# A change to a kernel

A Trainium2 kernel in Tile. Each change is traced through the code before it is run; then its result is given, and at the end why.

## The inputs

From the reference program:

~~~python
D_MODEL = 1024
BATCH = 1
SEQ = 256
DEPTH = 4
N_MIXERS = 3
D_INNER = D_MODEL
PLE_DIM = 256
CONV_WIDTH = 3
SSM_GROUP = 16
SSM_STATE = 64
SSM_GROUPS = D_INNER // SSM_GROUP
DT_MIN = 1e-3
DT_MAX = 1e-1
RWKV_HEAD = 64
RWKV_HEADS = D_INNER // RWKV_HEAD
DECAY_LORA = 64
ICLR_LORA = 64
RWKV_GN_EPS = 64e-5
LN_EPS = 1e-5
DN_ALPHA = (2 * DEPTH) ** 0.25
DN_BETA = (8 * DEPTH) ** -0.25
N_CONV = (DEPTH + 2) // 3
N_SSM = (DEPTH + 1) // 3
N_RWKV = DEPTH // 3
DEPTH_2 = 2
GRID_W = 64
CTX_LEN = 256
HEAD_DIM = 64
Q_BLOCK = 128
EPS = 1e-6
ROPE_THETA = 10000.0
D_FF = 2816
ADA_STD = 0.02
N_MOD = 9
A_HEADS = 8
A_KV_HEADS = 2
B_HEADS = 8
B_NOPE = 64
B_ROPE = 32
B_VDIM = 64
B_KV_RANK = 256
B_QK = B_NOPE + B_ROPE
C_HEADS = 8
C_DK = 64
C_DV = 64
C_CHUNK = 64
D_HEADS = 8
D_WIN_H = 8
D_WIN_W = 16
N_EVEN = (DEPTH_2 + 1) // 2
N_ODD = DEPTH_2 // 2
A_QW = A_HEADS * HEAD_DIM
A_KVW = A_KV_HEADS * HEAD_DIM
B_QW = B_HEADS * B_QK
AB_IN = A_QW + 2 * A_KVW + B_QW + B_KV_RANK + B_ROPE
def setup_inputs(seed=0):
    out = dict(first_inputs(seed))
    for name, value in second_inputs(seed + 1).items():
        if name != "x":
            out[name + "_2"] = value
    return out
def setup_inputs(seed=0):
    import zlib
    import numpy as np
    out = dict(_drawn_inputs(seed))
    spreads = {}
    factors = {'ssm_lam_re': 64.0,
     'ssm_lam_im': 64.0,
     'ssm_log_dt': 64.0,
     'ssm_b_re': 64.0,
     'ssm_b_im': 64.0,
     'ssm_c_re': 64.0,
     'ssm_c_im': 64.0,
     'ssm_w_glu': 3.661,
     'ssm_b_glu': 8.0,
     'rwkv_w1': 8.0,
     'rwkv_w2': 8.0,
     'rwkv_a0': 8.0,
     'rwkv_a1': 8.0,
     'rwkv_a2': 8.0,
     'rwkv_k_k': 8.0,
     'rwkv_k_a': 8.0,
     'rwkv_lnx_g': 8.0,
     'rwkv_lnx_b': 8.0,
     'ab_a_qn_2': 8.0,
     'ab_a_kn_2': 8.0,
     'ab_b_qn_2': 8.0,
     'ab_b_kn_2': 8.0,
     'ab_b_kvn_2': 8.0,
     'hgrn_lb_2': 5.909,
     'cd_c_gn_2': 5.783,
     'cd_d_qn_2': 8.0,
     'cd_d_kn_2': 8.0,
     'cd_d_rpb_2': 23.068}
    for name, (base, spread) in spreads.items():
        noise = np.random.default_rng([zlib.crc32(name.encode()), seed]).standard_normal(out[name].shape)
        drawn = base * np.exp(spread * noise) if base else spread * noise
        out[name] = jnp.asarray(drawn.astype(out[name].dtype))
    for name, factor in factors.items():
        out[name] = (out[name] * factor).astype(out[name].dtype)
    return out
~~~

## The kernel

This version passes the check below. Parts that the changes do not touch are left out, as marked.

~~~python
import itertools
from contextlib import ExitStack
import numpy as np
import concourse.bass as bass
import concourse.tile as tile
from concourse import mybir
F32 = mybir.dt.float32
F32R = mybir.dt.float32r
BF16 = mybir.dt.bfloat16
U8 = mybir.dt.uint8
AF = mybir.ActivationFunctionType
ALU = mybir.AluOpType
AX = mybir.AxisListType
PSUM = bass.MemoryType.PSUM
D = 1024
S = 256
NCH = D // 128
ALPHA = 8 ** 0.25
MAGIC = 12582912.0
TWO_PI = 6.2831853
# ... lines 21 to 31 left out
def blocks(tl, mt=1):
    n, k, _ = tl.shape
    t = tl.reshape(n // mt, mt, k // 128, 128, 128)
    return np.ascontiguousarray(t.transpose(0, 3, 2, 1, 4)).reshape(n // mt, 128, -1)
def wblocks(w, cols=None, mt=1):
    cols = range(0, w.shape[1], 128) if cols is None else cols
    return blocks(tiles_of(w, cols), mt)
def wsplit(w):
    h = w.shape[0] // 2
    b = np.stack([wblocks(w[:h], mt=2), wblocks(w[h:], mt=2)], axis=1)
    return np.ascontiguousarray(b).reshape(-1, 128, b.shape[-1])
def fcols(v):
    v = np.asarray(v)
    return v.reshape(-1, v.shape[-1] // 128, 128).transpose(2, 0, 1).reshape(128, -1)
def tok(x):
    return np.ascontiguousarray(x.T.reshape(-1, 128, x.shape[0]).transpose(1, 0, 2))
class Cols:
    def __init__(self):
        self.at, self.parts, self.n = {}, [], 0
    def add(self, name, a):
        a = np.asarray(a, np.float32)
        self.at[name] = self.n
        self.parts.append(a)
        self.n += a.shape[1]
    def array(self):
        return np.ascontiguousarray(np.concatenate(self.parts, axis=1))
def constants():
    groups = {}
    c = groups["base"] = Cols()
    c.add("ident", np.eye(128))
# ... lines 62 to 67 stand in the diff
    c = groups["rwkv"] = Cols()
    s_, t_ = np.arange(64)[:, None], np.arange(64)[None, :]
    strict, incl = (s_ < t_) * 1.0, (s_ <= t_) * 1.0
    c.add("p1mask", np.block([[strict, incl], [strict, incl]]))
    two = lambda m: np.kron(np.eye(2), m)
    c.add("ltmask", two(strict.T))
    c.add("eye", np.tile(np.eye(64), (2, 1)))
    for lv in range(6):
        b = 1 << lv
        m = (s_ // (2 * b) == t_ // (2 * b)) & (s_ // b % 2 == 0) & (t_ // b % 2 == 1)
        c.add(f"lv{lv}", np.tile(m * 1.0, (2, 1)))
    c.add("lvT0", two(((s_ == t_ + 1) & (s_ % 2 == 1)) * 1.0))
    c = groups["rwkv"]
    c.add("restart", np.broadcast_to((np.arange(S) % 64 != 0) * 1.0, (128, S)))
    c = groups["second"] = Cols()
# ... lines 83 to 85 left out
    ca, sa, ra = rope_head(64)
    cb, sb, rb = rope_head(32)
    c.add("cos_a", np.tile(ca.T, (2, 1)))
    c.add("sin_a", np.tile(sa.T, (2, 1)))
    c.add("rot_a", np.kron(np.eye(2), ra))
    full = lambda v, fill: np.concatenate([np.full((64, S), fill), v.T, np.full((32, S), fill)])
    c.add("cos_b", full(cb, 1.0))
# ... lines 93 to 101 left out
def rope_head(dim):
# ... lines 103 to 110 left out
    cc, sc = one(t % 64, dim // 2)
# ... lines 112 to 117 left out
    return np.concatenate([cr, cc], -1), np.concatenate([sr, sc], -1), m
def pack(inp):
# ... lines 120 to 124 left out
    order = [q * D + m * 128 for m in range(NCH) for q in (1, 2, 3, 0)]
# ... lines 126 to 132 left out
    st = lambda v: np.asarray(v).reshape(32, 128).T
# ... lines 134 to 136 left out
    p.add("lam_re", st(a["ssm_lam_re"][0]))
    p.add("lam_im", st(a["ssm_lam_im"][0]))
    p.add("log_dt", st(np.repeat(a["ssm_log_dt"][0][:, None], 64, 1)))
    p.add("ssm_d", fcols(a["ssm_d"][0]))
    p.add("b_glu", fcols(a["ssm_b_glu"][0]))
    bc = np.zeros((4, 128, 32, 32), np.float32)
    for e in range(2):
        for q, n in enumerate(("ssm_b_re", "ssm_b_im")):
            bc[q, e * 64:e * 64 + 64, :, e * 16:e * 16 + 16] = a[n][0, e::2].transpose(1, 0, 2)
        for q, n in enumerate(("ssm_c_re", "ssm_c_im")):
# ... lines 147 to 152 left out
    w1 = np.zeros((D, 256), np.float32)
# ... lines 154 to 161 left out
    o["cond"] = np.concatenate([a["c_2"], a["c_ctx_2"].reshape(1, D)])
    p.add("ada_b", fcols(a["ada_b_2"]))
    F = 2816
    for l in range(2):
        w = a["ada_w_2"][l]
        o[f"ada{l}"] = np.ascontiguousarray(w.T).reshape(72, 128, D)
        for h in range(2):
            w1, w3 = (tiles_of(a[n][l, h], range(0, F, 128)) for n in ("ffn_w1_2", "ffn_w3_2"))
            o[f"ffn_in{l}{h}"] = blocks(np.stack([w1, w3], axis=1).reshape(44, D, 128))
            w2 = a["ffn_w2_2"][l, h]
            for j, (r0, r1) in enumerate(FFN_PARTS):
# ... lines 173 to 175 left out
    z = lambda n: np.zeros((D, n), np.float32)
# ... lines 177 to 185 left out
    two = lambda v: np.tile(np.asarray(v).reshape(-1, 1), (2, 1))
# ... lines 187 to 195 left out
    row, col = t // 64, t % 64
    left = np.clip(col - 8, 0, 48)
    dr = row[None, :] - row[:, None] + 7
    dc = col[None, :] - col[:, None] + 15
    inside = (col[None, :] >= left[:, None]) & (col[None, :] < left[:, None] + 16)
# ... lines 201 to 203 left out
    for n, v in (("rwkv_lnx_g", fcols(a["rwkv_lnx_g"][0])), ("ln_g", fcols(a["ln_g"])), ("norm_g", fcols(a["norm_g_2"])), ("a_qn", two(a["ab_a_qn_2"][0])), ("a_kn", two(a["ab_a_kn_2"][0])),
                 ("b_qn", pad(a["ab_b_qn_2"][0])), ("b_kn", pad(a["ab_b_kn_2"][0])), ("c_gn", two(a["cd_c_gn_2"][0])), ("d_qn", two(a["cd_d_qn_2"][0])), ("d_kn", two(a["cd_d_kn_2"][0])),
# ... lines 206 to 213 left out
TABLES = dict(exp=(AF.Exp, AF.Tanh), sig=(AF.Tanh, AF.Sigmoid), ln=(AF.Ln, AF.Exp), trig=(AF.Sin,), gelu=(AF.Gelu_apprx_tanh, AF.Tanh), silu=(AF.Silu, AF.Tanh, AF.Sin))
BANKS = dict(mm=3, st=1, ca=2, cb=2)
class Stream:
# ... lines 217 to 229 left out
    def wants_shared(self):
        return isinstance(self.req, tuple) and self.req[0] in self.shared
# ... lines 232 to 235 left out
    def step(self):
        if not isinstance(self.req, tuple):
# ... lines 238 to 240 left out
        if shared and key in self.cache:
            w = self.cache.pop(key)
        else:
# ... lines 244 to 246 left out
            elif shared and self.keeps():
# ... lines 248 to 251 left out
def free_size(ap):
    n = 1
    for d in ap.shape[1:]:
        n *= d
    return n
class Model:
    def __init__(self):
        self.writes, self.used, self.rings = {}, {}, {}
    def box(self, ap):
        (ps, pn), *free = ap.ap
        p, f = divmod(ap.offset, ps) if ps else (0, ap.offset)
        return p, p + pn, f, f + 1 + sum((n - 1) * abs(k) for k, n in free)
# ... lines 264 to 276 left out
    def free(self, key, bufs):
# ... lines 278 to 285 left out
class Engine:
# ... lines 287 to 289 left out
    def place(self, ready, dur):
        for i, (s, e) in enumerate(self.gaps):
            start = max(s, ready)
            if start + dur <= e:
                self.gaps[i:i + 1] = [g for g in ((s, start), (start + dur, e)) if g[1] > g[0] + 0.05]
                return start + dur
        start = max(self.t, ready)
        if start > self.t + 0.05:
            self.gaps.append((self.t, start))
        self.t = start + dur
        return self.t
    def any_time(self, dur):
        now = self.net.now()
        self.gaps = [g for g in self.gaps if g[1] > now - EARLY]
        self.place(now - EARLY, dur)
    def __getattr__(self, name):
        f, net = getattr(self.eng, name), self.net
        def call(*args, **kw):
# ... lines 308 to 312 left out
            end = self.place(max(m.ready(v, self) for v in ins + outs), self.fixed + free_size(outs[0]) / self.rate)
# ... lines 314 to 318 left out
            return f(**kw)
        return call
class TensorE:
    def __init__(self, net):
        self.net, self.t = net, net.nc.tensor
    def count(self, dur, out, ins):
        net = self.net
        m = net.model
        net.idle += max([0.0] + [m.ready(v, self) - net.now() for v in ins + [out]])
        net.cost += dur
# ... lines 329 to 340 stand in the diff
        self.t.matmul(out, lhsT=lhsT, rhs=rhs, start=start, stop=stop)
    def transpose(self, out, in_, ident):
        self.count(0.11, out, [in_])
        self.t.transpose(out, in_, ident)
class Net:
    def __init__(self, tc, ap, pat, cat, es):
        self.tc, self.nc, self.ap, self.pat, self.cat = tc, tc.nc, ap, pat, cat
        nc = self.nc
        self.cost = self.idle = 0.0
        self.T = TensorE(self)
        self.V, self.A = Engine(self, nc.vector, 0.07, 960.0, 0.25), Engine(self, nc.scalar, 0.1, 1200.0, 0.15)
        self.model, self.end = Model(), 0.0
        self.const = self.pool(es, "const", 1)
        self.cs = {}
        self.pr = self.const.tile([128, ap["params"].shape[1]], F32, name="pr")
# ... lines 356 to 359 left out
        for i, e in enumerate((1e-5, 1e-6, 64e-5, MAGIC, 1.5707963)):
# ... lines 361 to 369 left out
        self.junk = self.few.tile([128, D], BF16, name="junk")
        self.side, self.next = None, 0.0
        self.pre = None
        self.parts, self.stage = [0, 0], ""
        self.sums = {}
# ... lines 375 to 385 left out
    def ps(self, pool="mm"):
        return self.model.alloc(self.psum[pool].tile([128, 512], F32, name="ps_" + pool), pool, BANKS[pool])
    def slot(self, i, shape, name, dt=F32):
        return self.model.alloc(self.slots.tile([128, *shape], dt, name=name, tag=f"s{i}"), i, 1)
    def pair(self, i, j, name):
        return tuple(self.slot(k, [NCH, S], f"{name}_{q}", F32R) for k, q in ((i, "hi"), (j, "lo")))
    def tmp(self, tag, n=S):
        b = 2 if tag in ("td", "te") else 3
        return self.model.alloc(self.t1.tile([128, n], F32, name=tag, bufs=b), tag, b)
    def big(self, name):
        self.second = self.model.alloc(self.const.tile([128, 2304], F32, name=name, tag="second"), "second", 1)
        return self.second
# ... lines 398 to 401 left out
    def consts(self, group, tile_=None):
        src = self.ap["const_" + group]
        self.cs[group] = self.const.tile([128, src.shape[1]], F32, name="cs_" + group) if tile_ is None else tile_
        self.nc.sync.dma_start(out=self.cs[group], in_=src)
    def c(self, name, n=128, off=0):
        g, k = self.cat[name]
        return self.cs[g][:, k + off:k + off + n]
    def p(self, name, off=0, n=1):
        k = self.pat[name] + off
        return self.pr[:, k:k + n]
    def act(self, out, in_, func, **kw):
        if func == AF.Ln and self.acts != "ln":
            self.tc.keep_in_program_order(self.A.preload_act_table_set("natural_log_exp_and_others"))
            self.acts = "ln"
            i = self.A.activation(out=out, in_=in_, func=func, **kw)
            self.tc.keep_in_program_order(i)
            return i
        if func not in TABLES.get(self.acts, ()):
            self.acts = next((n for n, t in TABLES.items() if func in t), self.acts)
        return self.A.activation(out=out, in_=in_, func=func, **kw)
# ... lines 422 to 439 left out
    def par(self, gens, width, last=None, most=3):
        todo, live = iter(gens), []
        last = [last, 0.0, None] if last else None
        while True:
            while len(live) < width and (not live or self.chains < most):
                g = next(todo, None)
                if g is None:
                    break
                live.append([g, 0.0, None])
                self.chains += 1
            both = live + ([last] if last else [])
            if not both:
                return
            c = next((c for c in both if c[1] <= self.now()), None)
            if c is None:
                yield Until(max(min(c[1] for c in both), self.now() + 0.01))
                continue
            self.end = self.now()
            try:
                y = c[0].send(c[2])
            except StopIteration:
                if c is last:
                    last = None
                else:
                    live.remove(c)
                    self.chains -= 1
                continue
            c[2] = None
            if isinstance(y, tuple):
                c[2] = yield y
            else:
                c[1] = y if isinstance(y, Until) else self.end
    def get(self, req):
# ... lines 473 to 482 left out
        nc.scalar.activation(out=hi[:, :n], in_=w[:, :n], func=AF.Copy)
# ... lines 484 to 488 left out
    def split(self, x, hi, lo):
        self.A.activation(out=hi, in_=x, func=AF.Copy)
        self.V.tensor_tensor(out=lo, in0=x, in1=hi.bitcast(F32), op=ALU.subtract)
    def mm3(self, out, w, x, m=0, k0=0, start=True, stop=True):
        T = self.T
        if not isinstance(w, tuple):
            for k in range(w.shape[1]):
                T.matmul(out, lhsT=w[:, k, m * 128:(m + 1) * 128], rhs=x[:, k0 + k], start=start and k == 0, stop=stop and k == w.shape[1] - 1)
            return
        (wh, wl), (xh, xl) = w, x
        kc = wh.shape[1]
# ... lines 500 to 505 left out
    def mm3g(self, out, w, x, m=0):
        n = (w[0] if isinstance(w, tuple) else w).shape[1]
        f = lambda t, k: t[:, k:min(k + PIECE, n)]
        for k in range(0, n, PIECE):
            if k and self.fine:
                yield Until(self.now())
            part = tuple(f(t, k) for t in w) if isinstance(w, tuple) else f(w, k)
            self.mm3(out, part, x, m, k, k == 0, k + PIECE >= n)
    def mm3t(self, out, x, w, t0, k0=0, start=True, stop=True):
        T = self.T
        (wh, wl), (xh, xl) = w, x
        kc = wh.shape[1]
# ... lines 518 to 523 left out
        return self.slot(slots[0], [NCH, S], what) if name in RAW else self.pair(*slots, what)
    def put(self, dst, k, tmp, f):
        if isinstance(dst, tuple):
            f(tmp)
            self.split(tmp, dst[0][:, k], dst[1][:, k])
        else:
            f(dst[:, k])
    def linear(self, name, x, take, kc=8, mt=1, tiles=None):
        n = self.ap[name].shape[0]
# ... lines 533 to 540 left out
    def bsum(self, lhsT, src, nch, n=S):
        ps = self.ps(min(("st", "mm"), key=lambda n: max(self.model.free(n, BANKS[n]) + 0.1, self.now())))
# ... lines 543 to 545 left out
    def rsqrt(self, ms, eps, scale=1.0):
        V = self.V
        y, t = self.tmp("tc"), self.tmp("tc")
        self.act(y, ms, AF.Ln, bias=self.fixed[eps] if eps else 0.0, scale=scale)
        self.act(y, y, AF.Exp, scale=-0.5)
        self.A.activation(out=t, in_=y, func=AF.Square)
        V.scalar_tensor_tensor(out=t, in0=ms, scalar=eps / scale, in1=t, op0=ALU.add, op1=ALU.mult)
        V.scalar_tensor_tensor(out=y, in0=t, scalar=3.0 / scale, in1=y, op0=ALU.subtract, op1=ALU.mult)
# ... lines 554 to 562 left out
        self.A.activation(out=t[:, k], in_=x, func=AF.Square)
    def load_x(self):
        x = self.xp.tile([128, NCH, S], F32, name="x")
        hi, lo = self.pair(0, 1, "x0")
        for h in range(4):
            s = slice(2 * h, 2 * h + 2)
# ... lines 569 to 578 left out
    def conv(self, X, j):
# ... lines 580 to 582 left out
        st = {}
        def take(t, ps):
            m, q = divmod(t, 4)
            if q == 0:
                st["cg"] = self.tmp("ta")
                self.A.activation(out=st["cg"], in_=ps, func=AF.Copy)
            elif q == 1:
                u = self.tmp("tb", S + 2)
                nc.gpsimd.memset(u[:, 0:2], 0.0)
                self.V.tensor_tensor(out=u[:, 2:], in0=st["cg"], in1=ps, op=ALU.mult)
                c = st["c"] = self.tmp("ta")
                k = lambda i: self.p("conv_k", (j * 3 + i) * NCH + m)
                self.A.activation(out=c, in_=u[:, 0:S], func=AF.Copy, scale=k(0))
                self.V.scalar_tensor_tensor(out=c, in0=u[:, 1:S + 1], scalar=k(1), in1=c, op0=ALU.mult, op1=ALU.add)
                self.V.scalar_tensor_tensor(out=c, in0=u[:, 2:S + 2], scalar=k(2), in1=c, op0=ALU.mult, op1=ALU.add)
            elif q == 2:
                st["z"] = self.tmp("te")
                self.act(st["z"], ps, AF.Silu)
                self.V.tensor_tensor(out=st["c"], in0=st["c"], in1=st["z"], op=ALU.mult)
            else:
                c = st["c"]
# ... lines 604 to 617 left out
    def ple_proj(self, i):
# ... lines 619 to 622 left out
        for k in range(2):
            pf = t[:, 0, k] if raw else self.tmp("te")
# ... lines 625 to 627 left out
        yield from self.linear(f"ple_proj{i}", t[:, 0] if raw else (t[:, 0], t[:, 1]), lambda m, ps: self.A.activation(out=pp[:, m], in_=ps, func=AF.Copy), 2, 4)
        return pp
    def ple_norm(self, R, i, split=True, free=2):
# ... lines 631 to 633 left out
        total = self.slot(free, [S], "total")
        def take(m, ps):
            t = self.tmp("ta")
            self.act(t, ps, AF.Tanh, scale=0.5)
# ... lines 638 to 656 left out
        xs = self.pair(0, 1, "xs") if split else None
        for k in range(NCH):
            self.V.scalar_tensor_tensor(out=r[:, k], in0=r[:, k], scalar=self.p("ln_g", i * NCH + k), in1=rstd, op0=ALU.mult, op1=ALU.mult)
            self.A.activation(out=x[:, k], in_=r[:, k], func=AF.Identity, bias=self.p("ln_b", i * NCH + k))
            if split:
                self.split(x[:, k], xs[0][:, k], xs[1][:, k])
        self.hold -= 1
        yield 6.0
        return x, xs
    def ssm_prep(self):
# ... lines 667 to 673 stand in the diff
        small = lambda: (lambda k: t11[:, k:k + 32])(1024 + 32 * next(cnt))
        tt = lambda o, a, b, op: V.tensor_tensor(out=o, in0=a, in1=b, op=op)
        MUL, ADD, SUB = ALU.mult, ALU.add, ALU.subtract
        half_pi = self.fixed[1.5707963]
        lr, li = self.p("lam_re", n=32), self.p("lam_im", n=32)
        rho, f2 = (self.few.tile([128, 32], F32, name=n) for n in ("rho", "f2"))
        dt, er, f, k = (small() for _ in range(4))
        self.act(dt, self.p("log_dt", n=32), AF.Exp)
        tt(er, lr, dt, MUL)
        self.act(rho, er, AF.Exp)
        tt(f, li, dt, MUL)
        V.tensor_scalar(out=f, in0=f, scalar1=0.15915494309189535, scalar2=None, op0=MUL)
        V.tensor_scalar(out=k, in0=f, scalar1=MAGIC, scalar2=MAGIC, op0=ADD, op1=SUB)
        tt(f, f, k, SUB)
        s1, c1, xr, xi, den, cr, ci, t = (small() for _ in range(8))
        self.act(s1, f, AF.Sin, scale=TWO_PI / 2)
        A.activation(out=c1, in_=f, func=AF.Abs)
        self.act(c1, c1, AF.Sin, scale=-TWO_PI / 2, bias=half_pi)
        tt(xr, s1, s1, MUL)
        tt(xr, xr, rho, MUL)
        V.tensor_scalar(out=t, in0=rho, scalar1=-1.0, scalar2=None, op0=ADD)
        V.scalar_tensor_tensor(out=xr, in0=xr, scalar=-2.0, in1=t, op0=MUL, op1=ADD)
        tt(xi, s1, c1, MUL)
        V.scalar_tensor_tensor(out=xi, in0=xi, scalar=2.0, in1=rho, op0=MUL, op1=MUL)
        tt(den, lr, lr, MUL)
        tt(t, li, li, MUL)
        tt(den, den, t, ADD)
        V.reciprocal(out=den, in_=den)
        tt(cr, xr, lr, MUL)
        tt(t, xi, li, MUL)
        tt(cr, cr, t, ADD)
# ... lines 705 to 707 left out
        tt(ci, ci, t, SUB)
        tt(ci, ci, den, MUL)
        ar, c2r, c2i = (small() for _ in range(3))
        V.tensor_scalar(out=ar, in0=xr, scalar1=1.0, scalar2=None, op0=ADD)
        tt(c2r, ar, cr, MUL)
        tt(t, xi, ci, MUL)
        tt(c2r, c2r, t, SUB)
        tt(c2i, ar, ci, MUL)
        tt(t, xi, cr, MUL)
        tt(c2i, c2i, t, ADD)
        tt(rho, rho, rho, MUL)
        tt(f2, f, f, ADD)
        V.tensor_scalar(out=k, in0=f2, scalar1=MAGIC, scalar2=MAGIC, op0=ADD, op1=SUB)
        tt(f2, f2, k, SUB)
        sq = lambda i: self.slot(i, [2, 32, 32], f"ssm_s{i}")
        bm, bbar, cm, ca = sq(6), sq(7), sq(13), sq(12)
        btmp = t11[:, :1024].rearrange("p (j h) -> p j h", j=32)
        bT = [self.slot(4 + i, [2, NCH, 128], f"bT{i}") for i in range(2)]
        gm = t11[:, :1024].rearrange("p (c n) -> p c n", c=NCH)
        for q in (2, 3, 0, 1):
            yield 4.0
            nc.sync.dma_start(out=(bm, cm)[q // 2][:, q % 2], in_=self.ap["ssm_bc"][q].rearrange("p (j h) -> p j h", j=32))
        merge = lambda t: t.rearrange("p j h -> p (j h)")
        def complex_mul(out, m, vr, vi):
            for h in (slice(0, 16), slice(16, 32)):
                b = lambda v: v[:, h].unsqueeze(2).to_broadcast([128, 16, 32])
                tt(out[:, 0, h], m[:, 0, h], b(vr), MUL)
                tt(btmp[:, h], m[:, 1, h], b(vi), MUL)
                tt(out[:, 0, h], out[:, 0, h], btmp[:, h], SUB)
# ... lines 737 to 739 left out
                tt(out[:, 1, h], out[:, 1, h], btmp[:, h], ADD)
                yield 4.0
        yield 2.0
        yield from complex_mul(ca, cm, ar, xi)
        for m_ in (cm, ca):
            A.activation(out=m_[:, 1], in_=m_[:, 1], func=AF.Copy, scale=-1.0)
        for s_, (vr, vi) in ((1, (c2r, c2i)), (0, (cr, ci))):
            yield from complex_mul(bbar, bm, vr, vi)
            for q in range(2):
                for h in range(2):
                    ps = self.ps("ca")
                    for j in range(4):
                        c = 4 * h + j
                        T.transpose(ps[:, j * 128:j * 128 + 128], merge(bbar[:, q, 4 * c:4 * c + 4]), self.c("ident"))
                    A.activation(out=merge(bT[s_][:, q, 4 * h:4 * h + 4]), in_=ps, func=AF.Copy)
            if s_ == 0:
                for h in range(2):
                    ps = self.ps("ca")
                    for j in range(4):
# ... lines 759 to 767 stand in the diff
        V, A, T = self.V, self.A, self.T
        N = S // 2
        tt = lambda o, a, b, op: V.tensor_tensor(out=o, in0=a, in1=b, op=op)
        MUL, ADD, SUB = ALU.mult, ALU.add, ALU.subtract
        half_pi = self.fixed[1.5707963]
        while self.pre is None:
            next(self.side)
        tsh, t11, rho, f2, bT, gm, ca, cm = self.pre
        full = lambda i, n: self.slot(i, [NCH, S], n)
        u, sz = full(8, "u"), full(9, "sz")
        def take(m, ps):
            if m < NCH:
                A.activation(out=u[:, m], in_=ps, func=AF.Copy)
            else:
                self.act(sz[:, m - NCH], ps, AF.Silu)
        tiles, came = [0, 1] + [t for c in range(NCH) for t in ([c + 2] if c < 6 else []) + [NCH + c]], []
        def project():
# ... lines 785 to 847 stand in the diff
        ys = y if raw else self.pair(0, 1, "ys")
        for c in range(NCH):
            self.tc.keep_in_program_order(self.act(y[:, c], y[:, c], AF.Gelu_apprx_tanh))
            if not raw:
                self.split(y[:, c], ys[0][:, c], ys[1][:, c])
        yield 4.0
        g = self.operand("ssm_out", (2, 3), "g")
        hb = self.few.tile([128, NCH], F32, name="hb")
        V.tensor_scalar(out=hb, in0=self.p("b_glu", n=NCH), scalar1=0.5, scalar2=None, op0=MUL)
        def take_g(m, ps):
            th = self.tmp("ta")
            self.act(th, ps, AF.Tanh, scale=0.5, bias=hb[:, m:m + 1])
            V.scalar_tensor_tensor(out=th, in0=th, scalar=1.0, in1=y[:, m], op0=ADD, op1=MUL)
# ... lines 861 to 864 left out
    HALVES = (slice(0, 64), slice(64, 128))
    def rwkv(self, X):
# ... lines 867 to 869 left out
        V, A, T, G = self.V, self.A, self.T, nc.gpsimd
        MUL, ADD, SUB = ALU.mult, ALU.add, ALU.subtract
        I32 = mybir.dt.int32
        cs = self.slot(13, [2048], "rwkv_c")
        n = self.ap["const_rwkv"].shape[1]
        self.consts("rwkv", cs[:, :n])
        lora = cs[:, n:n + 2 * S].rearrange("p (q t) -> p q t", q=2)
        G.memset(lora, 0.0)
        sv = [self.slot(11 + i, [2, D], f"sv{i}") for i in range(2)]
# ... lines 879 to 886 left out
        V.tensor_scalar(out=ka, in0=self.p("rwkv_k_a", n=NCH), scalar1=0.5, scalar2=None, op0=MUL)
        V.tensor_scalar(out=ka1, in0=ka, scalar1=-1.0, scalar2=1.0, op0=MUL, op1=ADD)
        V.tensor_scalar(out=hw0, in0=self.p("rwkv_w0", n=NCH), scalar1=0.5, scalar2=None, op0=MUL)
        V.tensor_scalar(out=ha0, in0=self.p("rwkv_a0", n=NCH), scalar1=0.5, scalar2=None, op0=MUL)
        def shift(dx, i):
            V.tensor_tensor(out=dx[:, i, 1:], in0=x[:, i, :S - 1], in1=x[:, i, 1:], op=SUB)
            V.tensor_scalar(out=dx[:, i, 0:1], in0=x[:, i, 0:1], scalar1=-1.0, scalar2=None, op0=MUL)
        def mix(dx, n, m, i):
            t = self.tmp("ta")
            V.scalar_tensor_tensor(out=t, in0=dx[:, i], scalar=self.p("rwkv_mu", n * NCH + i), in1=x[:, i], op0=MUL, op1=ADD)
# ... lines 897 to 909 left out
        pairs = {}
        def take(dst, n, slots):
            def f(i, ps):
                A.activation(out=dst[:, i], in_=ps, func=AF.Copy)
                if i == 0:
                    pairs[n] = self.pair(*slots, "mix")
                mix(dx, n, pairs[n], i)
            return f
        def low_rank(q, m):
# ... lines 919 to 921 left out
            self.act(lora[hd[q], q], ps[:64, :S], AF.Tanh if q == 0 else AF.Copy)
        yield from self.linear("rwkv_r", ms, take(r, 1, (2, 3)))
        yield from self.linear("rwkv_k", pairs[1], take(k, 2, (0, 1)))
        mv = pairs[2]
        for b in range(4):
            if b in (0, 2):
                ms = mixed(dx, 4 + b // 2, (2, 3))
            pss = [self.ps("ca") for tk in range(2)]
# ... lines 930 to 933 left out
            for tk in range(2):
                for h in range(2):
                    for e in range(2):
                        A.activation(out=hsel(svc(2 * tk + h)[hd[e], b * 256:b * 256 + 256], e), in_=hsel(pss[tk][hd[h], :256], e), func=AF.Copy)
            if b % 2:
                yield from low_rank(b // 2, ms)
        sets = []
        self.drain()
        for q in range(3):
            a = self.slot(2 * q, [2048], f"rw_a{q}") if q < 2 else self.big("rw_a2")[:, :2048]
            b = self.slot((1, 3, 10)[q], [2048], f"rw_b{q}")
            s_ = dict(arz=a[:, :1024], bk=a[:, 1024:1792], rate=a[:, 1792:2048], tag=("ca", "cb", "mm")[q])
            s_.update({n: b[:, 512 * i:512 * i + 512] for i, n in enumerate(("lt", "xi", "xt", "t1"))})
            G.memset(s_["arz"], 0.0)
            sets.append(s_)
        free = list(range(3))
        C0 = -0.5 * float(np.exp(-0.5))
        ch = lambda t: t.rearrange("p (c t) -> p c t", c=4)
        spare = lambda f: (sets[f % 3]["xi"][:, S:], sets[f % 3]["rate"])
        def rates(fs):
            w2 = [self.tmp("ta") for f in fs]
            for f, w in zip(fs, w2):
                nc.sync.dma_start(out=w[:, :128], in_=self.ap["rwkv_w2"][:, f * 128:f * 128 + 128])
            for f, w in zip(fs, w2):
                ps = self.ps("st")
                for q in range(2):
                    T.matmul(ps[:, q * S:q * S + S], lhsT=w[:, :128], rhs=lora[:, q], start=True, stop=True)
                for q, b in enumerate((hw0, ha0)):
                    self.act(spare(f)[q], ps[:, q * S:q * S + S], AF.Tanh, scale=0.5, bias=b[:, f:f + 1])
        rates(range(3))
        def heads(f):
            q_ = free.pop(0)
            d = sets[q_]
            pst = lambda: self.ps(d["tag"])
            two = lambda t: (t[:, :S], t[:, S:])
            hv = [slice(f * 128 + 64 * e, f * 128 + 64 * e + 64) for e in range(2)]
            (lw, cw), (ei, _), (kk, sq), (rn, ew) = (two(d[n]) for n in ("lt", "xi", "xt", "t1"))
            kv, bt, bv = sq, rn, r[:, f]
            tw, th = spare(f)
            V.tensor_scalar(out=kk, in0=k[:, f], scalar1=self.p("rwkv_k_k", f), scalar2=None, op0=MUL)
            A.activation(out=sq, in_=kk, func=AF.Square)
            V.tensor_scalar(out=lw, in0=tw, scalar1=C0, scalar2=C0, op0=MUL, op1=ADD)
            V.tensor_tensor_scan(out=cw, data0=self.c("restart", S), data1=lw, initial=0.0, op0=MUL, op1=ADD)
            V.tensor_tensor(out=lw, in0=cw, in1=lw, op=SUB)
# ... lines 978 to 982 left out
            self.act(ei, cw, AF.Exp, scale=-1.0)
            self.act(lw, lw, AF.Exp)
            V.scalar_tensor_tensor(out=kk, in0=kk, scalar=-(2.0 ** 35), in1=rn, op0=MUL, op1=MUL)
            arz = d["arz"].rearrange("p (c a e t) -> p c a e t", c=4, a=2, e=2)
            bk = d["bk"].rearrange("p (c a t) -> p c a t", c=4, a=3)
            V.tensor_scalar(out=kv, in0=th, scalar1=ka[:, f:f + 1], scalar2=ka1[:, f:f + 1], op0=MUL, op1=ADD)
            V.tensor_tensor(out=kv, in0=kv, in1=k[:, f], op=MUL)
            V.scalar_tensor_tensor(out=bt, in0=th, scalar=1.0, in1=kk, op0=ADD, op1=MUL)
# ... lines 991 to 993 left out
            A.activation(out=bk[:, :, 2], in_=bk[:, :, 0], func=AF.Copy)
# ... lines 995 to 997 left out
            for e in range(2):
                h = hd[e]
                V.scalar_tensor_tensor(out=arz[h, :, 0, e], in0=ch(kk)[h], scalar=-1.0, in1=ch(lw)[h], op0=MUL, op1=MUL)
# ... lines 1001 to 1006 left out
            A.activation(out=bv, in_=vt[:, :S], func=AF.Copy)
# ... lines 1008 to 1013 left out
            cm_ = lambda n, k=128: self.c(n, k).unsqueeze(1).to_broadcast([128, 4, k])
# ... lines 1015 to 1017 left out
            def both(out, f, g):
                for c in range(4):
                    for e in range(2):
                        T.matmul(out[hd[e], c * 64:c * 64 + 64], lhsT=f(c, e), rhs=g(c, e), start=True, stop=True)
            ps = pst()
            pp, pl = two(ps)
            both(pp, lambda c, e: arz[:, c, 0, e], lambda c, e: bk[:, c, 0])
            both(pl, lambda c, e: bk[:, c, 0], lambda c, e: arz[:, c, 0, e])
            twice = c4(pp).unsqueeze(2).to_broadcast([128, 4, 2, 64])
            V.tensor_tensor(out=e4(lt), in0=twice, in1=e4(cm_("ltmask")), op=MUL)
            A.activation(out=xi, in_=cm_("eye", 64), func=AF.Copy)
            V.copy_predicated(out=xi, mask=cm_("lv0", 64).bitcast(I32), data=c4(pl))
            A.activation(out=xt, in_=cm_("ident"), func=AF.Copy)
            V.copy_predicated(out=e4(xt), mask=e4(cm_("lvT0")).bitcast(I32), data=twice)
            yield 2.0
            for lv in range(1, 6):
                ps = pst()
                both(ps, lambda c, e: lt[:, c, hd[e]], lambda c, e: xi[:, c])
                A.activation(out=t1, in_=c4(ps[:, :S]), func=AF.Copy)
                yield 0.7
                ps = pst()
                both(ps, lambda c, e: xt[:, c, hd[e]], lambda c, e: t1[:, c])
# ... lines 1040 to 1047 left out
                for e in range(2):
                    A.activation(out=xt[hd[e], :, hd[e]], in_=c4(ps[:, :S])[hd[e]], func=AF.Copy)
# ... lines 1050 to 1056 left out
            for e in range(2):
# ... lines 1058 to 1060 left out
                A.activation(out=bkt[:, :, e], in_=c4(ps[:, :S]), func=AF.Copy)
# ... lines 1062 to 1065 left out
            for c in range(4):
# ... lines 1067 to 1073 left out
                A.activation(out=ba, in_=ps[:, 0:64], func=AF.Copy)
# ... lines 1075 to 1078 left out
                for e in range(2):
                    A.activation(out=v[op[e], hv[e]], in_=ps[op[e], 0:64], func=AF.Copy)
                yield 0.8
                if c < 3:
# ... lines 1083 to 1088 left out
                    else:
                        V.tensor_tensor(out=new, in0=ps[:, 0:64], in1=state, op=ADD)
# ... lines 1091 to 1097 left out
                A.activation(out=o[:, c * 64:c * 64 + 64], in_=ps[:, 0:64], func=AF.Copy)
                state = new
                yield 0.6
            sq, rn = two(d["lt"])
            mean = self.bsum(self.c("bdmean"), lambda _: o, 1)
            V.tensor_tensor(out=o, in0=o, in1=mean, op=SUB)
# ... lines 1104 to 1108 left out
            V.scalar_tensor_tensor(out=r[:, f], in0=o, scalar=self.p("rwkv_lnx_b", f), in1=bv, op0=ADD, op1=ADD)
            free.append(q_)
        self.fine = FINE & 2
        yield from self.par((heads(f) for f in range(NCH)), 3)
        self.fine = False
        self.drain()
        self.side, self.next = self.ada(self.slot(13, [2 * D], "cond1"), [(0, i, GAPS[1]) for i in range(PARTS, 9)] + [(1, i, GAPS[2 + (i > 2)]) for i in range(9)]), self.now()
# ... lines 1116 to 1121 left out
        def take_z(i, ps):
            t = self.tmp("ta")
# ... lines 1124 to 1129 left out
    def ada(self, cond, parts):
        nc = self.nc
        cb = cond[:, :2 * D].rearrange("p (s k) -> p s k", s=2)
        nc.sync.dma_start(out=cb, in_=self.ap["cond"].unsqueeze(0).to_broadcast([128, 2, D]))
        self.act(cb, cb, AF.Silu)
        for l, i, gap in parts:
            m = self.mod[:, l, i * NCH:(i + 1) * NCH]
            for t in range(NCH):
                w = self.ws.tile([128, D], F32, name="w")
                nc.sync.dma_start(out=w, in_=self.ap[f"ada{l}"][i * NCH + t])
                for s in range(2):
                    self.V.any_time(1.13)
                    nc.vector.scalar_tensor_tensor(out=self.junk, in0=w, scalar=1.0, in1=cb[:, s], op0=ALU.mult, op1=ALU.mult, accum_out=m[:, t, s:s + 1])
                if t == NCH - 1:
                    self.V.tensor_tensor(out=m, in0=m, in1=self.p("ada_b", l * 72 + i * NCH, NCH).unsqueeze(2).to_broadcast([128, NCH, 2]), op=ALU.add)
# ... lines 1145 to 1155 left out
    def norm_mod(self, l, g, i, x, s):
# ... lines 1157 to 1159 left out
        self.V.scalar_tensor_tensor(out=ga, in0=self.mod[:, l, (i + 1) * NCH:(i + 2) * NCH, s], scalar=1.0, in1=self.p("norm_g", (l * 3 + g) * NCH, NCH), op0=ALU.add, op1=ALU.mult)
# ... lines 1161 to 1164 left out
        sq = self.sums.pop(s)
# ... lines 1166 to 1168 left out
        for k in range(NCH):
            t = self.tmp("tc")
            sh = self.m(l, i, k, s)
            self.V.scalar_tensor_tensor(out=t, in0=x[:, k], scalar=ga[:, k:k + 1], in1=rs, op0=ALU.mult, op1=ALU.mult)
            self.A.activation(out=hi[:, k], in_=t, func=AF.Identity, bias=sh)
# ... lines 1174 to 1177 left out
    def ffn(self, l, h, x, s, last=False):
        nc = self.nc
        T = self.T
# ... lines 1181 to 1183 left out
        for j, (m0, m1) in enumerate(FFN_PARTS):
            for m in range(m0, m1):
# ... lines 1186 to 1188 left out
                t = self.tmp("td")
# ... lines 1190 to 1195 left out
            n = m1 - m0
# ... lines 1197 to 1201 left out
            for mt in range(NCH):
# ... lines 1203 to 1212 left out
                if m1 == 22 and not last:
# ... lines 1214 to 1223 left out
    def head_norm(self, outs, src, mean, gain, kind=None, tag="ca"):
        nc = self.nc
        V = self.V
        sq = self.tmp("ta")
        self.A.activation(out=sq, in_=src, func=AF.Square)
# ... lines 1229 to 1236 left out
        V.scalar_tensor_tensor(out=t, in0=src, scalar=gain, in1=rs, op0=ALU.mult, op1=ALU.mult)
        yield 1.6
        ps = self.ps(tag)
        self.T.matmul(ps[:, :S], lhsT=self.c("rot_" + kind), rhs=t, start=True, stop=True)
        v = self.tmp("tc")
        V.tensor_tensor(out=v, in0=ps[:, :S], in1=self.c("sin_" + kind, S), op=ALU.mult)
        V.tensor_tensor(out=t, in0=t, in1=self.c("cos_" + kind, S), op=ALU.mult)
# ... lines 1244 to 1247 left out
        ps = self.ps()
        self.mm3(ps[:, :S], w, xs)
        src = outs[0][1] if len(outs) == 1 else self.tmp("tb")
        self.A.activation(out=src, in_=ps[:, :S], func=AF.Copy)
        yield from self.head_norm(outs, src, mean, gain, kind, tag)
    def soft(self, q, k, nk, scale, pf, pt, qt, bias=None):
        nc = self.nc
        V, A, T = self.V, self.A, self.T
# ... lines 1256 to 1261 left out
        ps = self.ps("ca")
# ... lines 1263 to 1269 left out
        V.tensor_reduce(out=mx, in_=src, axis=AX.X, op=ALU.max)
        V.tensor_scalar(out=nb, in0=mx, scalar1=-sc, scalar2=None, op0=ALU.mult)
        self.act(p[:, :nk], src, AF.Exp, scale=sc, bias=nb, accum_out=sm)
        V.reciprocal(out=sm, in_=sm)
        V.tensor_scalar(out=p[:, :nk], in0=p[:, :nk], scalar1=sm, scalar2=None, op0=ALU.mult)
        yield 3.5 if bias is None else 4.3
        ps = self.ps("cb")
        for c in range(kc):
            T.transpose(ps[:, c * 128:c * 128 + 128], p[:, c * 128:c * 128 + 128], self.c("ident"))
        A.activation(out=pt[:, :kc, qs], in_=ps[:, :nk].rearrange("p (c t) -> p c t", c=kc), func=AF.Copy)
        pf.append(p)
    def attend(self, tiles, nk, pf, probs, done, begin=None):
        left, pts = {}, {}
        def chain(t, qt, e):
            q, k, v, scale, bias = tiles[t]
# ... lines 1285 to 1307 left out
    def mixer_ab(self, sh, l, x, s):
        nc = self.nc
        V, A, T = self.V, self.A, self.T
        xs = yield from self.norm_mod(l, 1, 3, x, s)
        at = slice(s * S, s * S + S)
# ... lines 1313 to 1360 left out
        yield from self.par((key(h) for h in range(8)), 2)
        yield from self.par((self.head_tile("ab_in", 9 + h, xs, [(every, qb[:, h])], self.c("b96"), self.p("b_qn"), kind("b"), tag) for h in range(8)), 2)
        yield 1.5
        ks, c0, nk = slice(s * S, 2 * S), 2 * s, (2 - s) * S
        tiles = []
# ... lines 1366 to 1370 left out
        if s:
            both = self.slot(4, [2, 2, 2, S], "pt")
# ... lines 1373 to 1385 left out
        V, A = self.V, self.A
# ... lines 1387 to 1396 left out
        tt = lambda o, a, b, op: V.tensor_tensor(out=o, in0=a, in1=b, op=op)
# ... lines 1398 to 1404 left out
        V.reciprocal(out=mx, in_=mx)
        tt(l0, l0, mx, ALU.mult)
        tt(l1, l1, mx, ALU.mult)
        V.tensor_scalar(out=fb, in0=l0, scalar1=0.5, scalar2=None, op0=ALU.mult)
# ... lines 1409 to 1413 left out
        at = slice(s * S, s * S + S)
# ... lines 1415 to 1421 left out
            ps = [self.ps(("ca", "cb")[s]) for tk in range(2)]
# ... lines 1423 to 1429 left out
        at = slice(s * S, s * S + S)
        return (self.head_tile("cd_k", t, xs, [(slice(0, 128), sh["dk"][:, t, at])], self.c("bdmean"), self.p("d_kn"), None, ("ca", "cb")[s]) for t in range(4))
    def cd_ctx(self, l):
        nc = self.nc
        V, A, T = self.V, self.A, self.T
        MUL = ALU.mult
# ... lines 1436 to 1441 left out
        left = [8]
# ... lines 1443 to 1457 left out
            ps = self.ps("cb")
# ... lines 1459 to 1462 left out
            ps = self.ps("cb")
# ... lines 1464 to 1471 left out
        yield from self.par((one(c, d) for c in range(4) for d in range(2)), 2, keys())
    def mixer_cd(self, l, x):
        nc = self.nc
        V, A, T, G = self.V, self.A, self.T, nc.gpsimd
        MUL, ADD = ALU.mult, ALU.add
        I32 = mybir.dt.int32
        tt = lambda o, a, b, op: V.tensor_tensor(out=o, in0=a, in1=b, op=op)
        hs = yield from self.norm_mod(l, 1, 3, x, 0)
# ... lines 1480 to 1510 left out
        def hgrn():
            for c2 in range(2):
                at = ats[c2]
                cs = slice(2 * c2, 2 * c2 + 2)
# ... lines 1515 to 1561 left out
            for c2 in range(2):
                for cc in range(2):
                    c, at = 2 * c2 + cc, ats[c2]
                    cs = slice(2 * c2, 2 * c2 + 2)
# ... lines 1566 to 1581 left out
        free = []
# ... lines 1583 to 1594 left out
        tiles = [(lambda e, t=t: dq[:, t, e], lambda e, t=t: dk[:, t], lambda e, c, t=t: vv(c)[:, 512 + 128 * t + 64 * e:576 + 128 * t + 64 * e], 64 ** -0.5, lambda e, qt, t=t: self.ap["cd_bias"][2 * t + e][:, qt]) for t in range(4)]
        nat = self.attend(tiles, 2 * S, free, lambda t: self.slot(5, [2, 4, S], "pt"), take, begin)
        yield from self.par(itertools.chain([hgrn()], nat, (split_out(t) for t in range(4))), 3, rest())
# ... lines 1598 to 1658 left out
~~~

## The check

Each version is built for the chip and then run in the instruction-level simulator with its race detector on. The run must end, and the outputs must be finite and agree with the reference within bounds. A version can fail by a data race, a semaphore race, a deadlock, NaN or inf, wrong values, a read of memory that it has not written, or a refusal by the build. The simulator fills memory that was never written with NaN and refuses most reads of bytes that still belong to an earlier tile. Tile gives a tile its slot at its first write; tiles of one tag take their slots in the order in which the code first writes them, while other ready work may be reordered; a deadlock over slots is found when the kernel is built.

## Change 1, to the kernel above

~~~diff
--- before.py
+++ after.py
@@ -62,6 +62,7 @@
     c.add("mean", np.full((128, 128), 1.0 / D))
     c = groups["ssm"] = Cols()
     c.add("tshift", np.broadcast_to(np.arange(S // 2) - S // 4, (128, S // 2)))
+    c.add("bd32", np.kron(np.eye(4), np.ones((32, 32))))
     c = groups["base"]
     bd = np.kron(np.eye(2), np.ones((64, 64)))
     c.add("bdmean", bd / 64)
@@ -329,12 +330,12 @@
         for v in ins:
             m.read(v, net.now())
         m.write(out, net.now(), self, 0.08)
-    def matmul(self, out, lhsT, rhs, start, stop):
+    def matmul(self, out, lhsT, rhs, start, stop, share=1):
         n, m = free_size(rhs), out.ap[0][1]
         if rhs.dtype == F32R:
             dur = n / 2400.0
-        elif m > 64:
-            dur = max(n, 128) / 600.0
+        elif m > 64 or share > 1:
+            dur = max(n, 128) / 600.0 / share
         else:
             dur = 0.06 + max(n, 32) / (1200.0 if m > 32 else 2400.0)
         self.count(dur + 0.002, out, [lhsT, rhs])
@@ -667,7 +668,7 @@
         nc = self.nc
         V, A, T = self.V, self.A, self.T
         N = S // 2
-        tsh = self.second[:, 2 * D:2 * D + N]
+        tsh = self.second[:, 2 * D:2 * D + N + 128]
         self.consts("ssm", tsh)
         t11 = self.slot(11, [2048], "ssm_s11")
         cnt = itertools.count()
@@ -759,9 +760,9 @@
                         c = 4 * h + j
                         for q in range(2):
                             T.matmul(ps[:, j * 128:j * 128 + 128], lhsT=merge(bbar[:, q, 4 * c:4 * c + 4]), rhs=merge(cm[:, q, 4 * c:4 * c + 4]), start=q == 0, stop=q == 1)
-                    A.activation(out=merge(gm[:, 4 * h:4 * h + 4]), in_=ps, func=AF.Copy)
+                    tt(gm[:, 4 * h:4 * h + 4], ps.rearrange("p (c n) -> p c n", c=4), self.c("bd32").unsqueeze(1).to_broadcast([128, 4, 128]), MUL)
             yield 3.0
-        self.pre = tsh, t11, rho, f2, bT, gm, ca, cm
+        self.pre = tsh[:, :N], t11, rho, f2, bT, gm, ca, cm
     def ssm(self, X):
         nc = self.nc
         x, xs = X
@@ -785,63 +786,69 @@
             for t in tiles:
                 yield from self.linear("ssm_in", xs or x, take, tiles=(t,))
                 came.append(t)
-        um = self.slot(6, [2, 2, 4, N], "um")
-        nc.gpsimd.memset(um, 0.0)
         y = full(10, "y")
         cn = self.slot(3, [2, 32, 32], "cn")
         for r, cc in ((0, ca), (1, cm)):
             A.activation(out=cn[:, r], in_=cc[:, 1], func=AF.Copy, scale=-1.0)
-        t1_ = self.slot(7, [2048], "ssm_s1")
-        sets = [t1_[:, :1024], t1_[:, 1024:], t11[:, 1024:]]
-        free = list(range(3))
-        yps, left = {}, {c: 4 for c in range(NCH)}
+        sets = [tuple(self.slot(k, [2048], f"ssm_m{k}") for k in ks) for ks in ((0, 1), (6, 7))]
+        free = list(range(2))
         halves = lambda t: t.rearrange("p (t r) -> p r t", r=2)
         two = lambda t: t.rearrange("p (q t) -> p q t", q=2)
-        def pairs(j):
-            c, i = divmod(j, 4)
+        lanes = [slice(32 * i, 32 * i + 32) for i in range(4)]
+        def group(c):
             while c not in came:
                 yield Until(self.now() + 0.3)
             q_ = free.pop(0)
-            m1, m2, cs, w = (two(sets[q_][:, 256 * q:256 * q + 256]) for q in range(4))
-            rows = slice(32 * i, 32 * i + 32)
-            uc = um[:, c % 2]
-            A.activation(out=uc[rows, :, i], in_=halves(u[rows, c]), func=AF.Copy)
-            v, kk = m2[:, 0], m2[:, 1]
-            A.activation(out=v, in_=tsh, func=AF.Identity, scale=f2[:, j:j + 1])
+            a, b = sets[q_]
+            m1, m2, w = (t.rearrange("p (i q t) -> p i q t", i=4, q=2) for t in (a[:, :1024], a[:, 1024:], b[:, :1024]))
+            co, si = (b[:, 1024 + 512 * k:1536 + 512 * k].rearrange("p (i t) -> p i t", i=4) for k in range(2))
+            v, kk = (a[:, 1024 + 512 * k:1536 + 512 * k].rearrange("p (i t) -> p i t", i=4) for k in range(2))
+            place = lambda i: 2 * (i % 2) + i // 2
+            uc = two(self.tmp("ta"))
+            A.activation(out=uc, in_=halves(u[:, c]), func=AF.Copy)
+            for i in range(4):
+                A.activation(out=v[:, place(i)], in_=tsh, func=AF.Identity, scale=f2[:, 4 * c + i:4 * c + i + 1])
             A.activation(out=kk, in_=v, func=AF.Identity, bias=self.fixed[MAGIC])
             V.scalar_tensor_tensor(out=v, in0=kk, scalar=MAGIC, in1=v, op0=SUB, op1=SUB)
-            self.act(cs[:, 1], v, AF.Sin, scale=-TWO_PI)
+            self.act(si, v, AF.Sin, scale=-TWO_PI)
             A.activation(out=v, in_=v, func=AF.Abs)
-            self.act(cs[:, 0], v, AF.Sin, scale=-TWO_PI, bias=half_pi)
-            co, si = (cs[:, q:q + 1].to_broadcast([128, 2, N]) for q in range(2))
+            self.act(co, v, AF.Sin, scale=-TWO_PI, bias=half_pi)
+            both = lambda t: t.unsqueeze(2).to_broadcast([128, t.shape[1], 2, N])
             yield 2.0
-            b = two(self.ps("ca")[:, :S])
-            for q in range(2):
-                for r in range(2):
-                    T.matmul(b[:, q], lhsT=bT[1 - r][:, q, c], rhs=uc[:, r, i], start=r == 0, stop=r == 1)
-            tt(m1, b, co, MUL)
-            tt(m2, b, si, MUL)
-            tt(w[:, 0], m1[:, 0], m2[:, 1], ADD)
-            tt(w[:, 1], m2[:, 0], m1[:, 1], SUB)
-            for q in range(2):
-                V.tensor_tensor_scan(out=w[:, q], data0=rho[:, j:j + 1].to_broadcast([128, N]), data1=w[:, q], initial=0.0, op0=MUL, op1=ADD)
-            tt(m1, w, co, MUL)
-            tt(m2, w, si, MUL)
+            ps = [self.ps(("ca", "cb")[q_]).rearrange("p (i q t) -> p i q t", i=2, q=2) for h in range(2)]
+            for g in range(2):
+                for q in range(2):
+                    for r in range(2):
+                        for h in range(2):
+                            i = lanes[2 * g + h]
+                            T.matmul(ps[h][:, g, q], lhsT=bT[1 - r][i, q, c], rhs=uc[i, r], start=r == 0, stop=r == 1, share=2)
+            for h in range(2):
+                hs = slice(2 * h, 2 * h + 2)
+                tt(m1[:, hs], ps[h], both(co[:, hs]), MUL)
+                tt(m2[:, hs], ps[h], both(si[:, hs]), MUL)
+            tt(w[:, :, 0], m1[:, :, 0], m2[:, :, 1], ADD)
+            tt(w[:, :, 1], m2[:, :, 0], m1[:, :, 1], SUB)
+            for i in range(4):
+                for q in range(2):
+                    x_ = w[:, place(i), q]
+                    V.tensor_tensor_scan(out=x_, data0=rho[:, 4 * c + i:4 * c + i + 1].to_broadcast([128, N]), data1=x_, initial=0.0, op0=MUL, op1=ADD)
+            tt(m1, w, both(co), MUL)
+            tt(m2, w, both(si), MUL)
             yield 4.0
-            if c not in yps:
-                yps[c] = self.ps("cb")
-            yp = two(yps[c][:, :S])
-            T.matmul(yp[rows, 0], lhsT=gm[:, c, rows], rhs=uc[:, 0, i], start=True, stop=False)
+            yp = two(self.ps("st")[:, :S])
+            for i in range(4):
+                T.matmul(yp[lanes[i], 0], lhsT=gm[:, c, lanes[i]], rhs=uc[:, 0], start=True, stop=False, share=4)
             for r, cc in ((0, ca), (1, cm)):
                 n = N - 1 + r
-                for k, (l_, m_) in enumerate(((cc[:, 0, j], m1[:, 0]), (cc[:, 0, j], m2[:, 1]), (cc[:, 1, j], m2[:, 0]), (cn[:, r, j], m1[:, 1]))):
-                    T.matmul(yp[rows, r, N - n:], lhsT=l_, rhs=m_[:, :n], start=r == 1 and k == 0, stop=k == 3)
+                for k in range(4):
+                    for i in range(4):
+                        j, o = 4 * c + i, place(i)
+                        l_, m_ = ((cc[:, 0, j], m1[:, o, 0]), (cc[:, 0, j], m2[:, o, 1]), (cc[:, 1, j], m2[:, o, 0]), (cn[:, r, j], m1[:, o, 1]))[k]
+                        T.matmul(yp[lanes[i], r, N - n:], lhsT=l_, rhs=m_[:, :n], start=r == 1 and k == 0, stop=k == 3, share=4)
             free.append(q_)
-            left[c] -= 1
-            if left[c] == 0:
-                V.scalar_tensor_tensor(out=halves(y[:, c]), in0=halves(u[:, c]), scalar=self.p("ssm_d", c), in1=two(yps.pop(c)[:, :S]), op0=MUL, op1=ADD)
+            V.scalar_tensor_tensor(out=halves(y[:, c]), in0=halves(u[:, c]), scalar=self.p("ssm_d", c), in1=yp, op0=MUL, op1=ADD)
         self.fine = FINE & 1
-        yield from self.par((pairs(j) for j in range(32)), 3, project())
+        yield from self.par((group(c) for c in range(NCH)), 2, project())
         self.fine = False
         yield 1.0
         raw = "ssm_glu" in RAW
~~~

### Trace

1. The hunks in order.
- `constants`: group "ssm" gains `bd32`, a 128×128 block-diagonal mask; the group grows from 128 to 256 columns.
- `TensorE.matmul`: a `share` argument that enters only the cost estimate.
- `ssm_prep`: `tsh` widens to `second[:, 2048:2304]`.
- `gm` is evacuated by a VectorE multiply with `bd32` instead of a ScalarE copy; `self.pre` hands on `tsh[:, :N]`.
- `ssm`: `um`, its memset and `t1_` go. Two work sets take slot tags s0, s1 and s6, s7. `pairs(j)` becomes `group(c)`. `uc` comes from tag "ta". Input matmuls use 32-row operands into two banks of "ca" or "cb". `yp` moves to "st". `par` width goes from 3 to 2.

2. Does the wider constant fit? `2 * D + N + 128` = 2304, and `big` allocates `[128, 2304]`. The DMA in `consts` writes 256 columns from a 256-column source. `c("bd32")` returns columns 128:256 of that view, written by the same DMA. `tsh[:, :N]` is `tshift` again. It fits exactly.

3. The `gm` multiply. `in0` is PSUM viewed `[128,4,128]`, `in1` is SBUF broadcast, the output is SBUF: one PSUM input, legal. Before, `uc[:, 0, i]` was zero outside rows 32i:32i+32, so only the diagonal block of `gm[:, c, rows]` counted. Now `rhs=uc[:, 0]` holds all 128 rows and the mask zeroes the off-diagonal blocks. The sums agree.

4. Input matmuls, values and banks. `bT[s][32i + h', q, c, :]` is the transpose of `bbar[:, q, 4c + i, h']`, so contracting over lane i alone equals the old zero-masked contraction. Order for g=0, q=0: (r0,h0) lane 0 to `ps[0][:,0,0]` start; (r0,h1) lane 1 to `ps[1][:,0,0]` start; then r1 on both, accumulating. Each bank's group closes before the next start in that bank, so no partial sum loses its bits. For g=1, lanes 2 and 3 write `ps[0][:,1]` and `ps[1][:,1]`. `place` gives 0, 2, 1, 3 for i = 0..3; `m1[:, 0:2]` comes from `ps[0]` (lanes 0, 2) and `m1[:, 2:4]` from `ps[1]` (lanes 1, 3), matching `place`.

5. Do two row tiles write one bank unordered? `ps[0]` is written from row tile 0 (g=0) and row tile 64 (g=1); `ps[1]` from row tiles 32 and 96. The Trainium skill, "PSUM — Partial Sum Buffer", states that writes from different row tiles into one bank and quadrant collide when they overlap in time. The last lane-0 matmul into `ps[0]` and the first lane-2 matmul into it are separated by one lane-1 matmul only, and no line puts a wait there. This remains a possible bank conflict.

6. Output matmuls. For lane i, `yp[lane, 0]` starts with the `gm` matmul, clearing the bits of quadrant i of the "st" bank only; r=0 accumulates into columns 1:128 over k = 0..3; r=1, k=0 starts again after r=0 has finished for every lane, writing columns 128:256. Quadrants are independent, data is not cleared, and all 256 columns are written before the read into `y[:, c]`. Correct. Aliasing in set `a`: `v`, `kk` share bytes with `m2` and are dead after the second Sin. "st" has one bank, but allocation, writes and final read lie in one segment without a yield.

7. Who held s0 and s1 before the new tiles? `ple_norm` ends with `xs = self.pair(0, 1, "xs") if split else None` and returns `x, xs`; `ssm` unpacks `x, xs = X`. `slot` uses `tag=f"s{i}"`, modelled with one buffer. The projection reads `xs or x`. The old code kept away from s0 and s1 during `par` (it used 6, 7, 11) and reused them only afterwards for `ys`. The call that passes `split` for this layer is left out. The default is `split=True`, and the `xs or x` form allows either.

8. Run `par` by hand with `xs` present. `live` = group(0), group(1); `last` = `project`. `tiles` = 0, 1, 2, 8, 3, 9, ..., sixteen in all. group(0) yields until 0 is in `came`. After tile 0, `free.pop(0)` gives `q_ = 0`, so `a, b` are `ssm_m0` (s0) and `ssm_m1` (s1). The write `A.activation(out=v[:, place(0)], ...)` is the first write of `ssm_m0` and needs slot s0, which `xs_hi` holds until its last reader, the matmuls of tile 15. `self.act(si, ...)` likewise needs s1 from `xs_lo`. Fifteen projection tiles are traced after that point.

9. Does the delay close into a cycle? A late slot alone is only a wait, since other ready work may be reordered; the test is whether tile 15 depends on anything behind group(0).
- Projection banks: "mm" has 3, freed by `take` into `u` (s8) and `sz` (s9), which need nothing from the groups.
- "ta" has 3 buffers. `uc` of group(0) is written at once and held until its `gm` matmuls into `yp`, which need `uc` and `gm` only, and its input matmuls, which need "ca" only. Those can run; the "ca" banks then stay held until `co`, `si` exist, which is after tile 15.
- group(0)'s `yp` takes the only "st" bank and holds it until `m1`, `m2` exist. Later groups stall on "st", "ca" and "cb".
- The weights ring `ws` is shared with side work such as `ada`; `get` and `linear` are left out. No printed line makes the projection wait on "ta", "st", "ca" or "cb".
So on the printed lines the projection finishes, s0 and s1 are released, and the groups follow. No cycle is shown. One would arise if side work or an ordered activation (`keep_in_program_order`) sat between a stalled group and the projection.

10. s6 and s7 held `bm` and `bbar`, last read in `ssm_prep`, which has set `self.pre` before `sets` is formed. `bT` (s4, s5), `ca` (s12), `cm` (s13), `gm` (s11) and `cn` (s3) are untouched. Later groups alternate through `free`; each set's regions are rewritten before being read. `ys` takes s0, s1 after the last group. Slot sizes stay at 8 KiB per partition.

11. Removed: the GpSimd memset of `um`, which no read now needs, since `uc` is fully written by one copy. Operands `lhsT` and `rhs` in step 4 both start at partition 32i, including 96, which the Trainium skill, "TensorE: Matmul & The Clock Gate", lists among the allowed tile positions.

12. Weighing. Values trace correct in steps 2 to 6. The slot reuse of steps 7 to 9 gives at most a wait on printed lines. The one unclosed point is step 5: lanes 0 and 2 share `ps[0]`, lanes 1 and 3 share `ps[1]`, with nothing but queue order between different row tiles. The split over h protects neighbours within one g only, not across the change of g. That is met in the first group, and the forecast is a PSUM bank conflict reported as a race.

Verdict before the run: it fails with a data race (chance of passing: 42 in 100).

### Result

The version failed with a data race.

~~~text
PsumBankConflict: PSUM bank conflict (core 0): PE WRITE(ps_ca_2232) and the earlier PE WRITE(ps_ca_2232) both use PSUM bank 4, partitions 0-31, and nothing orders them: the earlier instruction is PE instruction #1284 and engine PE is only synchronized with PE instructions through #1261. PSUM collision: two Tensor Engine matmuls from different row tiles (stationary operands at SBUF partitions 0 and 64, tiling mode 32x128) write the same PSUM bank quadrant (partitions 0-127 and 0-127) without ordering. The PE array runs different row tiles of one tiling mode concurrently; on trn2 this is NRT error 1004 (PSUM_COLLISION) at 4 or more fp32 columns per matmul and silently wrong sums at 1-2 columns.
Prior Instruction I-2240 :  PE Matmult out=[dt.float32@ps_ca_2232_set+128:[[512, 128], [1, 128]]] in=[dt.float32@ta_2178_set+128:[[256, 32], [1, 128]], dt.float32@bT0_205_set+1024:[[2048, 32], [1, 128]]] start_tensor_calc=False stop_tensor_calc=True tile_size=(32, 128) tile_position=(0, 0) 
Current Instruction I-2242 :  PE Matmult out=[dt.float32@ps_ca_2232_set+256:[[512, 128], [1, 128]]] in=[dt.float32@ta_2178_set+16384:[[256, 32], [1, 128]], dt.float32@bT1_206_set+131072:[[2048, 32], [1, 128]]] start_tensor_calc=True stop_tensor_calc=False tile_size=(32, 128) tile_position=(64, 0) 
~~~

## Trying a fix

Step 5 found this fault: ps_ca_2232 is ps[0]; I-2240 is lane 0's last matmul at tile position (0, 0), I-2242 lane 2's first at (64, 0). A repair can put a completed wait between row tiles that share a bank; fresh tiles per g supply it.

~~~diff
--- before.py
+++ after.py
@@ -816,15 +816,15 @@
             both = lambda t: t.unsqueeze(2).to_broadcast([128, t.shape[1], 2, N])
             yield 2.0
-            ps = [self.ps(("ca", "cb")[q_]).rearrange("p (i q t) -> p i q t", i=2, q=2) for h in range(2)]
             for g in range(2):
+                ps = [two(self.ps(("ca", "cb")[q_])[:, :S]) for h in range(2)]
                 for q in range(2):
                     for r in range(2):
                         for h in range(2):
                             i = lanes[2 * g + h]
-                            T.matmul(ps[h][:, g, q], lhsT=bT[1 - r][i, q, c], rhs=uc[i, r], start=r == 0, stop=r == 1, share=2)
-            for h in range(2):
-                hs = slice(2 * h, 2 * h + 2)
-                tt(m1[:, hs], ps[h], both(co[:, hs]), MUL)
-                tt(m2[:, hs], ps[h], both(si[:, hs]), MUL)
+                            T.matmul(ps[h][:, q], lhsT=bT[1 - r][i, q, c], rhs=uc[i, r], start=r == 0, stop=r == 1, share=2)
+                for h in range(2):
+                    o = place(2 * g + h)
+                    tt(m1[:, o], ps[h], co[:, o:o + 1].to_broadcast([128, 2, N]), MUL)
+                    tt(m2[:, o], ps[h], si[:, o:o + 1].to_broadcast([128, 2, N]), MUL)
             tt(w[:, :, 0], m1[:, :, 0], m2[:, :, 1], ADD)
             tt(w[:, :, 1], m2[:, :, 0], m1[:, :, 1], SUB)
~~~

Each PSUM tile now holds one lane. With two banks per tag, g=1 reuses a bank only after VectorE has read the g=0 tile, which orders the row tiles. Bank counts stay the same, and the reads precede the next allocation in the code, so no cycle arises among these tiles. The uc tile in "ta" lives longer, and a later fault in the output matmuls or the values could have been hidden; both look unlikely. Chance of passing: 84 in 100.

The patched version passed the check.

The run bears out the cause and the patch cures it; the patched version was not run on a chip. The wait it supplies is the one over slot reuse: a lane of g=1 that takes a bank waits for the VectorE reads of the g=0 lane that wrote that bank, while lanes in different banks may still overlap. The lines that create the PSUM pools are left out, so the two buffers of "ca" and "cb" are read from `BANKS`; with more buffers the two tiles could lie in different banks, which the rule allows too. Eight VectorE multiplies of one lane replace four of two lanes. The printed output matmuls need no mending, since their lanes are column tiles.

## Why change 1 failed

The deciding rule is in the Trainium skill, "PSUM — Partial Sum Buffer": different row tiles may not write one bank at the same time, and software must order them. Before the change each input matmul of `ssm` contracted over all 128 rows of the zero-padded `um`, so these matmuls were not split into row tiles. A chip would be exposed too: that page measures error 1004 when such writes overlap at 4 or more fp32 columns, and these write 128 (not run on a chip).

The trace in hindsight. Step 5 decided it, and it holds: it named the shared banks and the single lane-1 matmul between the two row tiles.

Steps 7 to 9 rested on left-out lines: the `split` argument for this layer, `get` and `linear`. Their deadlock doubt over s0 and s1 is settled for the build: a deadlock over slots is found when the kernel is built, and the failing version built and ran up to the bank conflict. The patched version keeps `place`, the mask of step 3 and the output matmuls of step 6, and its outputs agreed with the reference, which supports the values traced in steps 3, 4 and 6.

To carry over. When a change slices matmul operands to a part of the 128 rows, list for each PSUM tile the start partitions of the `lhsT` operands that write it, across every loop index. Two different row tiles of one tiling mode writing the same quadrants of one bank need separate banks, or a wait or an explicit drain between them, because TensorE queue order does not separate them.
